# A change to a kernel

A Trainium2 kernel in Tile. Each change is traced through the code before it is run; then its result is given, and at the end why.

## The inputs

From the reference program:

~~~python
D_MODEL = 1024
BATCH = 1
SEQ = 2048
DEPTH = 1
HEAD_DIM = 64
A_HEADS = 4
A_VDIM = 2 * HEAD_DIM
B_HEADS = 8
B_KV_HEADS = 2
B_GROUP = B_HEADS // B_KV_HEADS
IDX_HEADS = 8
IDX_DIM = 64
TOPK_MAX = 256
N_BUCKETS = 32
MAX_DISTANCE = 128
D_FF = 2816
CONV_W = 3
Q_BLOCK = 128
EPS = 1e-6
MIX_WIDTH = A_HEADS * A_VDIM + B_HEADS * HEAD_DIM
IN_SIZES = (A_HEADS * 2 * HEAD_DIM, A_HEADS * 2 * HEAD_DIM, A_HEADS * A_VDIM,
            B_HEADS * HEAD_DIM, B_KV_HEADS * HEAD_DIM, B_KV_HEADS * HEAD_DIM,
            IDX_HEADS * IDX_DIM, IDX_DIM, IDX_HEADS)
IN_COLS = sum(IN_SIZES)
kernel_name = 'hybrid_diffattn_dsa_convffn_block'
_drawn_inputs = setup_inputs
def setup_inputs(seed: int = 0) -> dict:
    key = jax.random.key(seed)
    ks = jax.random.split(key, 24)
    f32 = jnp.float32
    def nrm(k, shape, s):
        return jax.random.normal(k, shape, f32) * s
    L = DEPTH
    return {
        'x': nrm(ks[0], (BATCH, SEQ, D_MODEL), 1.0),
        'c': nrm(ks[1], (BATCH, D_MODEL), 1.0),
        'w_ada': nrm(ks[2], (L, D_MODEL, 6 * D_MODEL), 0.5 * D_MODEL ** -0.5),
        'b_ada': nrm(ks[3], (L, 6 * D_MODEL), 0.01),
        'g_attn': 1.0 + nrm(ks[4], (L, D_MODEL), 0.01),
        'w_in': nrm(ks[5], (L, D_MODEL, IN_COLS), D_MODEL ** -0.5),
        'q_norm_a': 1.0 + nrm(ks[6], (L, HEAD_DIM), 0.01),
        'k_norm_a': 1.0 + nrm(ks[7], (L, HEAD_DIM), 0.01),
        'q_norm_b': 1.0 + nrm(ks[8], (L, HEAD_DIM), 0.01),
        'k_norm_b': 1.0 + nrm(ks[9], (L, HEAD_DIM), 0.01),
        'lam_vecs': nrm(ks[10], (L, 4, HEAD_DIM), 0.1),
        'subln_a': 1.0 + nrm(ks[11], (L, A_VDIM), 0.01),
        'w_out': nrm(ks[12], (L, MIX_WIDTH, D_MODEL), MIX_WIDTH ** -0.5),
        'g_ffn': 1.0 + nrm(ks[13], (L, D_MODEL), 0.01),
        'w_up': nrm(ks[14], (L, D_MODEL, 2 * D_FF), D_MODEL ** -0.5),
        'conv_w': nrm(ks[15], (L, CONV_W, 2 * D_FF), CONV_W ** -0.5),
        'conv_b': nrm(ks[16], (L, 2 * D_FF), 0.01),
        'w_down': nrm(ks[17], (L, D_FF, D_MODEL), D_FF ** -0.5),
        'rel_bias': nrm(ks[18], (N_BUCKETS, A_HEADS + B_HEADS), 0.5),
    }
def setup_inputs(seed=0):
    import zlib
    import numpy as np
    out = dict(_drawn_inputs(seed))
    spreads = {}
    factors = {'b_ada': 4.817,
     'g_attn': 8.0,
     'q_norm_a': 8.0,
     'k_norm_a': 8.0,
     'q_norm_b': 8.0,
     'k_norm_b': 8.0,
     'lam_vecs': 6.337,
     'subln_a': 8.0,
     'g_ffn': 8.0,
     'conv_b': 8.0,
     'rel_bias': 3.213}
    for name, (base, spread) in spreads.items():
        noise = np.random.default_rng([zlib.crc32(name.encode()), seed]).standard_normal(out[name].shape)
        drawn = base * np.exp(spread * noise) if base else spread * noise
        out[name] = __import__('jax').numpy.asarray(drawn.astype(out[name].dtype))
    for name, factor in factors.items():
        out[name] = (out[name] * factor).astype(out[name].dtype)
    return out
~~~

## The kernel

This version passes the check below. Parts that the changes do not touch are left out, as marked.

~~~python
import itertools
import math
from contextlib import ExitStack
import numpy as np
import concourse.bass as bass
import concourse.tile as tile
from concourse import mybir
from concourse._compat import with_exitstack
from concourse.masks import make_identity
F32 = mybir.dt.float32
F16 = mybir.dt.float16
BF16 = mybir.dt.bfloat16
I32 = mybir.dt.int32
AF = mybir.ActivationFunctionType
ALU = mybir.AluOpType
AX = mybir.AxisListType
PSUM = bass.MemoryType.PSUM
DRAM = bass.MemoryType.DRAM
P = 128
T = 2048
D = 1024
KD = D // P
TT = 512
NT = T // TT
NB = T // P
FF = 2816
NFC = FF // P
IN_COLS = 2888
TOPK = 256
EPS = 1e-6
NEG = -1e30
NEGS = -1e38
BIG = 2.0 ** 100
LAM0 = 0.8 - 0.6 * math.exp(-0.3 * 0)
EXPM = 0x7F800000
GROUPS = [
# ... lines 37 to 39 left out
    ("bm", [(2048, 256), (2816, 72)]),
    ("av", [(1024, 512)]),
    ("iq", [(2304, 512)]),
]
FK = [1, 1, 1, 1.2, 1, 1]
OA, OB = .5, 1
E0 = [0, .1, .1, 1, 0, .5, 0, .4, .7, .7, 1]
PRI0, PRA0, PRB0 = 0, 0, 0
PRI, PRA, PRB = 0, 0, 0
EV = 0
RESTN = 4 + 13 * 9 + 37 + 11 * 5
SMALL = 6
SHORT = 8
ORDER = [4, 5, 3, 0, 1, 2]
NE = 4
BUFS = dict(r2k=7, sq=2, wst=4, k4=4, big=4, ring=10, nb=5, q=4, qi=2, ki=2, hl=3, pT=4, f2k=8, g=12, wu=3, mask=2)
ATT0 = dict(big=6, ring=4, nb=5, q=4, ki=1, hl=3, pT=3)
N0 = 100
R_REST = 0.75
R_FIRST = 0.2
RUNS = [(0, 2), (2, 2), (4, 4), (8, 4), (12, 2), (14, 2)]
IW = [(0, .5), (0, .5), (.5, 1.8), (2, 2.8), (3, 3.8), (4, 4.8)]
def bucket_starts():
    n = np.arange(1, 512, dtype=np.float32)
    large = 16 + (np.log(n / np.float32(16)) / np.float32(math.log(8.0)) * np.float32(16)).astype(np.int32)
    large = np.minimum(large, 31)
    return [int(n[np.argmax((large >= b) & (n >= 16))]) for b in range(17, 32)]
@with_exitstack
def block_kernel(ctx: ExitStack, tc, x, c, w_ada, b_ada, g_attn, w_in, q_norm_a, k_norm_a, q_norm_b, k_norm_b,
                 lam_vecs, subln_a, w_out, g_ffn, w_up, conv_w, conv_b, w_down, rel_bias, out, dbg=None, stop=None):
    nc = tc.nc
    dbg = dbg or {}
    x2, out2 = x[0], out[0]
    V, S, G, PE = nc.vector, nc.scalar, nc.gpsimd, nc.tensor
    GE = G
    consts = ctx.enter_context(tc.tile_pool(name="consts", bufs=1))
    small = ctx.enter_context(tc.tile_pool(name="small", bufs=SMALL))
    dram = ctx.enter_context(tc.tile_pool(name="dram", bufs=1, space=DRAM))
    def mm_ps(name="mm", w=512):
        return psum.tile([P, 512], F32, name=name, tag="mm", bufs=PSB["mm"])[:, :w]
    def tp_ps(name="tp"):
        tag = "tp" if "tp" in PSB else "mm"
        return psum.tile([P, 512], F32, name=name, tag=tag, bufs=PSB[tag])
    idf = consts.tile([P, P], F32, name="idf")
    make_identity(nc, idf)
    ones_b = consts.tile([P, P], BF16, name="ones_b")
    V.memset(ones_b, 1.0)
    mhalf = consts.tile([P, 8], F32, name="mhalf")
    V.memset(mhalf, -0.5)
    def column(name, n=1):
        return consts.tile([P, n], F32, name=name)
    def stiny(name, n=1, dt=F32):
        return small.tile([P, n], dt, name=name)
    def pow2_floor(out_, in_):
        V.tensor_scalar(out_.bitcast(I32), in_.bitcast(I32), EXPM, None, op0=ALU.bitwise_and)
    def pow2_inv(out_, in_, e):
        V.tensor_scalar(out_.bitcast(I32), in_.bitcast(I32), -1.0, float((254 + e) << 23), op0=ALU.mult, op1=ALU.add)
    def all_max(pool, out_, in_):
        m = pool.tile([P, P], F32, name="am_b", bufs=2)
        V.tensor_copy(m, in_.to_broadcast([P, P]))
        pm = tp_ps("am")
        PE.transpose(pm[:, :P], m, idf)
        V.tensor_reduce(out_, pm[:, :P], op=ALU.max, axis=AX.X, apply_absolute_value=True)
    def woven(*gens):
        live = [[g_, 0.0, float(w_)] for g_, w_ in gens]
        while live:
            e = min(live, key=lambda a: a[1] / a[2])
            try:
                y_ = next(e[0])
                e[1] += y_
                yield y_
            except StopIteration:
                live.remove(e)
    def until_none(g_):
        for y_ in g_:
            if y_ is None:
                return
            yield y_
    def sooner(n_, g_):
        while True:
            with tc.high_priority(n_):
                y_ = next(g_, False)
            if y_ is False:
                return
            yield y_
    def weave(*gens):
        for _ in woven(*gens):
            pass
    def pipeline(units):
# ... lines 129 to 131 left out
        while True:
            if not done:
                u = next(it, None)
                done = u is None
                if not done:
                    hist.insert(0, list(u))
            if done:
                hist.insert(0, [])
            hist = hist[:4]
            live = [u_[i] for i, u_ in enumerate(hist) if i < len(u_)][::-1]
            if not live:
                return
            while live:
# ... lines 145 to 149 left out
    convT = consts.tile([P, 4, 44], F32, name="convT")
    gvec = consts.tile([P, 64], F32, name="gvec")
    gaT, gfT, baT = gvec[:, 0:8], gvec[:, 8:16], gvec[:, 16:64]
    sc = column("sc", 8)
    ones = consts.tile([P, P], F32, name="ones")
    V.memset(ones, 1.0)
    def vec_setup(pool):
        rows = pool.tile([88, P], F32, name="rows", tag="rows", bufs=1)[0:72]
# ... lines 158 to 164 left out
        cT = pool.tile([P, 8], F32, name="cT")
        V.tensor_copy(cT, pt[:, 0:8])
        th = pool.tile([P, 8], F32, name="sc_th")
# ... lines 168 to 170 left out
    def conv_setup(pool):
        for half in range(2):
            crow = pool.tile([88, P], F32, name="crow", tag="rows", bufs=1)
            for jj in range(2):
                j = 2 * half + jj
                src = conv_w[0, j] if j < 3 else conv_b[0]
                keep(nc.sync.dma_start(crow[44 * jj:44 * jj + 44], src.rearrange("(n p) -> n p", p=P)))
            pt = tp_ps()
            PE.transpose(pt[:, :88], crow, idf[:88, :88])
            V.tensor_copy(convT[:, 2 * half:2 * half + 2, :].rearrange("p a b -> p (a b)"), pt[:, :88])
            yield 0.5
    modT = consts.tile([P, 48], F32, name="modT")
    rows_of = {}
    keep = tc.keep_in_program_order
    anchor = {}
    def set_anchor(bi):
        anchor[bi.ins.engine] = bi.ins
    def hold(bi):
        tc.add_manual_dep(bi.ins, anchor0[bi.ins.engine].name,
                          mybir.DependencyInfo(mybir.DependencyClass.NoSync, mybir.DependencyReason.DATA), reason="order")
    pacing = False
    def pace(bi):
        if pacing and bi.ins.engine in anchor:
            tc.add_manual_dep(bi.ins, anchor[bi.ins.engine].name,
                              mybir.DependencyInfo(mybir.DependencyClass.NoSync, mybir.DependencyReason.DATA), reason="order")
    def ada_load(pool, g, kk):
        if g < 2 and kk == 0:
            wt = pool.tile([P, 2, D], F32, name="wst", tag="wp", bufs=2)
        else:
            wt = pool.tile([P, 2, D], F32, name="wst", bufs=BUFS["wst"])
        nc.sync.dma_start(wt, w_ada[0, kk * P:(kk + 2) * P, g * D:(g + 1) * D].rearrange("(k p) n -> p k n", p=P))
        return wt
    def ada_column(g, pm):
        V.tensor_tensor(modT[:, g * 8:(g + 1) * 8], pm[:, :8], baT[:, g * 8:(g + 1) * 8], op=ALU.add)
    def ada(pool, g):
        acc = pool.tile([P, D], F32, name="ada_acc", tag={1: "wp", 2: "row", 5: "row"}.get(g, "acc"), bufs=2 if g == 1 else 1)
        row = g in (2, 5)
        if row:
            V.memset(acc, 0.0)
            nc.sync.dma_start(acc[0:1], b_ada[0:1, g * D:(g + 1) * D])
        for kk in range(0, 8, 2):
            wt = ada_load(pool, g, kk)
            for k in range(2):
                s = sc[:, kk + k:kk + k + 1]
                if kk + k == 0 and not row:
                    V.tensor_scalar(acc, wt[:, k], s, None, op0=ALU.mult)
                else:
                    V.scalar_tensor_tensor(acc, wt[:, k], s, acc, op0=ALU.mult, op1=ALU.add)
            yield 1
        for _ in range(8 if g > 2 else 0):
            yield 1
        if row:
            for h in range(2):
                hs = slice(h * 512, (h + 1) * 512)
                pm = mm_ps()
                PE.matmul(pm, ones, acc[:, hs], start=True, stop=True)
                V.tensor_copy(acc[:, hs], pm)
            rows_of[g] = acc
            return
        pm = tp_ps()
        for j in range(8):
            PE.matmul(pm[:, j:j + 1], acc[:, j * P:(j + 1) * P], ones[:, 0:1], start=True, stop=True)
        ada_column(g, pm)
    def h_scale(pool, name, gT, g0):
# ... lines 235 to 251 left out
    def w_load(pool, src):
        nk = src.shape[0] // P // 2
        tiles = []
        for i in range(2):
            tiles.append(pool.tile([P, nk, src.shape[1]], F32, name="wst", bufs=BUFS["wst"]))
            nc.sync.dma_start(tiles[i], src[i * nk * P:(i + 1) * nk * P].rearrange("(k p) n -> p k n", p=P))
        return tiles
    def scale_of(mx, s, inv):
        V.tensor_scalar(mx, mx, 1e-30, None, op0=ALU.max)
        e = stiny("prep_e", 1, I32)
        V.tensor_scalar(e, mx.bitcast(I32), 23, None, op0=ALU.logical_shift_right)
        V.tensor_scalar(e, e, -1.0, 409.0, op0=ALU.mult, op1=ALU.add)
        V.tensor_scalar(s.bitcast(I32), e, 1, 23, op0=ALU.logical_shift_right, op1=ALU.logical_shift_left)
        pow2_inv(inv, s, 0)
    def prep(pool, tiles, dst, w, inv, s_out=None, n2_out=None, done=None, held=False, gain=None):
        nk = tiles[0].shape[1]
        step = max(1, 1024 // w)
        pn = psum.tile([P, 512], F32, name="pn", tag="pn", bufs=2)
        prev = None
        pieces = [(i, k0, min(nk, k0 + step)) for i in range(len(tiles)) for k0 in range(0, nk, step)]
        ss = None if n2_out is not None else stiny("prep_ss", 8)
        def sums():
            sq, i, k0, k1 = prev
            for k in range(k0, k1):
                PE.matmul(pn[:, :w], ones_b, sq[:, k - k0], start=(i + k == 0), stop=(i == 1 and k == nk - 1))
        for n_, (i, k0, k1) in enumerate(pieces):
            src = tiles[i][:, k0:k1, :w]
            if gain is not None:
                for k in range(k1 - k0):
                    pace(GE.tensor_tensor(src[:, k], src[:, k], gain, op=ALU.mult))
            sq = pool.tile([P, step, w], BF16, name="prep_sq", tag="sq", bufs=BUFS["sq"])
            q_ = S.activation(sq[:, :k1 - k0], src, AF.Square, accum_out=None if ss is None else ss[:, n_:n_ + 1])
            if held:
                hold(q_)
                held = False
            else:
                pace(q_)
            if ss is None:
                if prev:
                    sums()
                prev = (sq, i, k0, k1)
            yield 1
        yield 1
        mx = n2_out if n2_out is not None else stiny("prep_mx")
        if ss is None:
            sums()
            V.tensor_reduce(mx, pn[:, :w], op=ALU.max, axis=AX.X)
        else:
            PE.matmul(pn[:, :len(pieces)], ones, ss[:, :len(pieces)], start=True, stop=True)
            V.tensor_reduce(mx, pn[:, :len(pieces)], op=ALU.add, axis=AX.X)
        s = s_out if s_out is not None else stiny("prep_s")
        scale_of(mx, s, inv)
        for i, k0, k1 in pieces:
            hi, lo = dst(i)(0), dst(i)(1)
            if len(hi.shape) == 4:
                for c_ in range(k0, k1):
                    src = tiles[i][:, :, c_ * P:(c_ + 1) * P]
                    pace(S.activation(hi[:, :, c_], src, AF.Copy, scale=s))
                    pace(V.scalar_tensor_tensor(lo[:, :, c_], src, s, hi[:, :, c_], op0=ALU.mult, op1=ALU.subtract))
            else:
                src = tiles[i][:, k0:k1, :w]
                pace(S.activation(hi[:, k0:k1], src, AF.Copy, scale=s))
                pace(V.scalar_tensor_tensor(lo[:, k0:k1], src, s, hi[:, k0:k1], op0=ALU.mult, op1=ALU.subtract))
            if done and k1 == nk:
                done(i)
            yield 1
    def rms_rows(xt, n, xn, junk):
        ss = stiny("h_ss", 8)
        for b in range(n):
            S.activation(junk, xt[b], AF.Square, accum_out=ss[:, b:b + 1])
        V.tensor_scalar(ss[:, 0:n], ss[:, 0:n], 1.0 / D, EPS, op0=ALU.mult, op1=ALU.add)
        G.tensor_tensor(ss[:, 4:4 + n], ss[:, 0:n], mhalf[:, 0:n], op=ALU.pow)
        for b in range(n):
            V.tensor_scalar(xn[b], xt[b], ss[:, 4 + b:5 + b], None, op0=ALU.mult)
    def h_chunk(pool, xn, k, gp, sp, hT, c0, tag, bufs):
        pt = tp_ps()
        n = len(xn) * P
        for b, x_ in enumerate(xn):
            PE.transpose(pt[:, b * P:(b + 1) * P], x_[:, k * P:(k + 1) * P], idf)
        hf = pool.tile([P, TT], F32, name="h_f", tag=tag, bufs=bufs)
        a = S.activation(hf[:, :n], pt[:, :n], AF.Identity, scale=gp[:, k:k + 1], bias=sp[:, k:k + 1])
        V.tensor_copy(hT[:, 0, k, c0:c0 + n], hf[:, :n])
        b = V.tensor_tensor(hT[:, 1, k, c0:c0 + n], hf[:, :n], hT[:, 0, k, c0:c0 + n], op=ALU.subtract)
        return a, b
    def acc3(ps, a, b, nk, k0=0, first=True, last=True):
        for k in range(k0, k0 + nk):
            PE.matmul(ps, a(0, k), b(0, k), start=(first and k == k0), stop=False)
            PE.matmul(ps, a(0, k), b(1, k), start=False, stop=False)
            PE.matmul(ps, a(1, k), b(0, k), start=False, stop=(last and k == k0 + nk - 1))
    def split(hi, lo, src, scale):
        S.activation(hi, src, AF.Copy, scale=scale)
        V.scalar_tensor_tensor(lo, src, scale, hi, op0=ALU.mult, op1=ALU.subtract)
    VS = 2.0 ** -14
    QS = 2.0 ** 12
    PB = 14
    inv_in = column("inv_in", 6)
    eps_in = column("eps_in", 6)
    def gain(pool, name, qg, kg):
        t = pool.tile([P, 2], F32, name=name + "_t")
# ... lines 351 to 365 left out
    ka_s = [dram.tile([P, 4, 4, 256], F16, name=f"ka_s{t}") for t in range(NT)]
    va_s = [dram.tile([P, 4, 4, 256], F16, name=f"va_s{t}") for t in range(NT)]
    kb_s = [dram.tile([P, 2, 4, 256], F16, name=f"kb_s{t}") for t in range(NT)]
    vb_s = [dram.tile([P, 2, 4, 128], F16, name=f"vb_s{t}") for t in range(NT)]
    ki_s = [dram.tile([P, 4, 256], F16, name=f"ki_s{t}") for t in range(NT)]
    qa_s = [dram.tile([P, 2048], F16, name=f"qa_s{b}") for b in range(NB)]
    qb_s = [dram.tile([P, 1024], F16, name=f"qb_s{b}") for b in range(NB)]
    qi_s = [dram.tile([P, 4, 1024], F16, name=f"qi_s{t}") for t in range(NT)]
    ot_s = [dram.tile([P, KD, 4, 2, P], F16, name=f"ot_s{t}") for t in range(NT)]
    iw_all = consts.tile([P, NB, 8], F32, name="iw_all")
    def width(g):
        return sum(n for _, n in GROUPS[g][1])
    def w_in_load(pool, g):
        tiles = [pool.tile([P, 4, 512], F32, name="win", bufs=2) for _ in range(2)]
        for i in range(2):
            o = 0
            for c0, n in GROUPS[g][1]:
                nc.sync.dma_start(tiles[i][:, :, o:o + n],
                                  w_in[0, i * 512:(i + 1) * 512, c0:c0 + n].rearrange("(k p) n -> p k n", p=P))
                o += n
        return tiles
    def w_in_first(pool, g, wg, tiles):
        w = width(g)
        sg = stiny("sg")
        yield from prep(pool, tiles, lambda i: lambda hl: wg[:, hl, 4 * i:4 * i + 4, :w], w, inv_in[:, g:g + 1],
                        s_out=sg, held=(g == ORDER[1]))
        ee = eps_in[:, g:g + 1]
        V.tensor_scalar(ee, sg, sHa, None, op0=ALU.mult)
        V.tensor_tensor(ee, ee, ee, op=ALU.mult)
        V.tensor_scalar(ee, ee, EPS, None, op0=ALU.mult)
    def head_norm(pool, ps, g, nh, out_, rep=1):
        sq = pool.tile([P, 512], F32, name="hn_sq", tag="h_f", bufs=2)
        S.activation(sq[:, :nh * 64], ps[:, :nh * 64], AF.Square)
        t = stiny("hn_t", 8)
        V.tensor_reduce(t[:, :nh], sq[:, :nh * 64].rearrange("p (h d) -> p h d", d=64), op=ALU.add, axis=AX.X)
        V.tensor_scalar(t[:, :nh], t[:, :nh], 1.0 / 64, eps_in[:, g:g + 1], op0=ALU.mult, op1=ALU.add)
        r = stiny("hn_r", 8)
        G.tensor_tensor(r[:, :nh], t[:, :nh], mhalf[:, :nh], op=ALU.pow)
        src = ps[:, :nh * 64].rearrange("p (h d) -> p h d", d=64)
        if rep == 2:
            V.tensor_tensor(out_, src[:, :, None, :].to_broadcast([P, nh, 2, 64]),
                            r[:, :nh, None, None].to_broadcast([P, nh, 2, 64]), op=ALU.mult)
        else:
            V.tensor_tensor(out_, src, r[:, :nh, None].to_broadcast([P, nh, 64]), op=ALU.mult)
    bt = {}
    def proj_unit(pool, t, g, b, wg, hT):
        name, w, blk = GROUPS[g][0], width(g), 4 * t + b
        d = {}
        def mm():
            ps = mm_ps(w=w)
            acc3(ps, lambda hl, k: hT[:, hl, k, b * P:(b + 1) * P], lambda hl, k: w_at(wg, hl, k, slice(0, w)), KD)
            if name == "av":
                va = pool.tile([P, 4, 2, P], F16, name="p_va", tag="r2k", bufs=BUFS["r2k"])
                split(va[:, :, 0, :], va[:, :, 1, :], ps.rearrange("p (h e) -> p h e", h=4), VS)
                nc.sync.dma_start(va_s[t][:, :, b], va.rearrange("p h l e -> p h (l e)"))
            elif name == "aq":
                d["qn"] = pool.tile([P, 8, 2, 64], F32, name="qn", tag="k4", bufs=BUFS["k4"])
                head_norm(pool, ps, g, 8, d["qn"], rep=2)
            elif name in ("ak", "bq"):
                d["qn"] = pool.tile([P, 8, 64], F32, name="kn", tag="kn", bufs=2)
                head_norm(pool, ps, g, 8, d["qn"])
            else:
                qn = d["qn"] = pool.tile([P, 3, 2, 64], F32, name="bn", tag="kn", bufs=2)
                V.tensor_copy(qn[:, 2], ps[:, None, 256:320].to_broadcast([P, 2, 64]))
                V.tensor_copy(iw_all[:, blk], ps[:, 320:328])
                if b == 0:
                    bt["v"] = pool.tile([P, 2, 4, 128], F16, name="p_vb", tag="r2k", bufs=BUFS["r2k"])
                    bt["k"] = pool.tile([P, 2, 4, 256], F16, name="p_kb", tag="k4", bufs=BUFS["k4"])
                    bt["i"] = pool.tile([P, 4, 256], F16, name="p_ki", tag="r2k", bufs=BUFS["r2k"])
# ... lines 435 to 441 left out
        def post():
            qn = d.get("qn")
            if name == "aq":
                for half in range(2):
                    qa = pool.tile([P, 4, 2, P], F16, name="p_qa", tag="r2k", bufs=BUFS["r2k"])
# ... lines 447 to 451 left out
            elif name in ("ak", "bq"):
# ... lines 453 to 455 left out
                kt = pool.tile([P, 4, 2, P], F16, name="p_kt", tag="r2k", bufs=BUFS["r2k"])
# ... lines 457 to 464 left out
            elif name == "bm":
                pt = tp_ps()
                for j in range(3):
                    PE.transpose(pt[:, j * P:(j + 1) * P], qn[:, j].rearrange("p r d -> p (r d)"), idf)
                kb, ki = d["k"][:, :, b], d["i"][:, b]
                split(kb[:, :, 0:P], kb[:, :, P:2 * P], pt[:, 0:256].rearrange("p (g q) -> p g q", g=2), gb_c)
                split(ki[:, 0:128], ki[:, 128:256], pt[:, 256:384], VS)
                if b == 3:
                    nc.sync.dma_start(kb_s[t], d["k"])
# ... lines 474 to 476 left out
    def iq_unit(pool, t, pr, wg, hT):
        def mm():
            ps = mm_ps()
            acc3(ps, lambda hl, k: w_at(wg, hl, k, slice(pr * P, (pr + 1) * P)), lambda hl, k: hT[:, hl, k, :], KD)
            qi = pool.tile([P, 4, 2, P], F16, name="p_qi", tag="r2k", bufs=BUFS["r2k"])
            for r in range(2):
                rs = slice(r * 64, r * 64 + 64)
                split(qi[rs, :, r, :], qi[64 - r * 64:128 - r * 64, :, r, :],
                      ps[rs].rearrange("p (b q) -> p b q", b=4), VS)
            nc.sync.dma_start(qi_s[t][:, :, 2 * pr * P:2 * pr * P + 2 * P], qi.rearrange("p b h q -> p b (h q)"))
            yield 5
        return [mm()]
    hTs = {}
    hT_s = {t: dram.tile([P, 2, KD, TT], F16, name=f"hT_s{t}") for t in (0, NT - 1)}
    def h_tile(pool, t, old=None):
        hTs.pop(old, None)
        hTs[t] = pool.tile([P, 2, KD, TT], F16, name="hT", bufs=3)
        if old is not None:
            nc.sync.dma_start(hTs[t], hT_s[t])
    def h_units(pool, t):
        h_tile(pool, t)
        for b0 in (0, 2):
            xt = []
            for b in range(4 * t + b0, 4 * t + b0 + 2):
                xt.append(pool.tile([P, D], F32, name="xt", tag="k4", bufs=BUFS["k4"]))
                nc.sync.dma_start(xt[-1], x2[b * P:(b + 1) * P])
            yield xt
            def one(k):
                if k == 0:
                    junk = pool.tile([P, D], BF16, name="junk", tag="kn", bufs=2)
                    rms_rows(xt, 2, xt, junk)
                    yield 0.5
                for bi in h_chunk(pool, xt, k, gpa, spa, hTs[t], b0 * P, "h_f", 2):
                    set_anchor(bi)
                yield 0.3
            for k in range(KD):
                yield [one(k)]
    def w_at(wg, hl, k, cols):
        return wg[k // 4][:, hl, k % 4, cols] if isinstance(wg, list) else wg[:, hl, k, cols]
    def proj_unit_of(pool, t, g, b, wg):
        return iq_unit(pool, t, b, wg, hTs[t]) if g == 5 else proj_unit(pool, t, g, b, wg, hTs[t])
    def wg_tile(pool):
        return pool.tile([P, 2, KD, 512], F16, name="wg", bufs=2)
    def first_units(pool, pool2, wg):
        def unit(n_, t, b):
            return proj_unit_of(pool, t, ORDER[n_], b, wgs[n_])
        def tile_(n_, t):
            for b in range(4):
                yield unit(n_, t, b)
        def prepare(n_):
            wgs[n_] = wg_tile(pool)
            yield [w_in_first(pool2, ORDER[n_], wgs[n_], tiles.pop(n_))]
            if n_ + 1 < 6:
                tiles[n_ + 1] = w_in_load(pool2, ORDER[n_ + 1])
        wgs = {0: wg}
        tiles = {1: w_in_load(pool2, ORDER[1])}
        for t in range(NT):
            hu = h_units(pool, t + 1) if t + 1 < NT else None
            for b in range(4):
                if hu and b in (0, 2):
                    next(hu)
                yield unit(0, t, b)
                if (t, b) == (0, 3):
                    nc.sync.dma_start(hT_s[0], hTs[0])
                    yield from prepare(1)
                if hu and b in (1, 3):
                    for _ in range(KD):
                        yield next(hu)
            if t == NT - 2:
                yield None
        hTs.pop(0)
        nc.sync.dma_start(hT_s[NT - 1], hTs[NT - 1])
        order = list(range(NT))
        for n_ in range(1, 4):
            order.reverse()
            for t in order:
                yield from tile_(n_, t)
                if t == order[0]:
                    yield from prepare(n_ + 1)
                    h_tile(pool, order[-1], t)
        yield from tile_(4, 0)
        yield from tile_(4, 1)
        yield from prepare(5)
        if EV == 1:
            yield from tile_(4, 2)
        if EV == 2:
            yield from tile_(4, 2)
            yield from tile_(5, 0)
            h_tile(pool, NT - 1, 0)
            yield None
        yield None
        if EV < 2:
            yield from tile_(5, 0)
            h_tile(pool, NT - 1, 0)
            yield None
        for n_, t in (((5, 1), (4, 2), (5, 2), (4, 3), (5, 3)) if not EV else ((5, 1), (5, 2), (4, 3), (5, 3))):
            yield from tile_(n_, t)
    wo_s = dram.tile([P, 2, KD, 2, 512], F16, name="wo_s")
    wu_s = [dram.tile([P, 4, 2, KD, P], F16, name=f"wu_s{g}") for g in range(11)]
    wd_s = [dram.tile([P, NFC, 2, 512], F16, name=f"wd_s{h}") for h in range(2)]
    inv_wo, inv_wu, inv_wd = column("inv_wo", 2), column("inv_wu", 11), column("inv_wd", 11)
    n2_wu = column("n2_wu", 11)
    def prep_rest(pool, todo):
        def to_dram(tiles, shape, view, dram_of, w, **kw):
            out_ = {}
            def dst(i):
                if i not in out_:
                    out_[i] = pool.tile(shape, F16, name="wp", bufs=2)
                return lambda hl: view(out_[i], hl)
            return prep(pool, tiles, dst, w, done=lambda i: dram_of(i, out_[i]), **kw)
        def wo_load(g):
            return w_load(pool, w_out[0, :, g * 512:(g + 1) * 512])
        def wo_(g, tiles):
            return to_dram(tiles, [P, 4, 2, 512], lambda o, hl: o[:, :, hl],
                           lambda i, o: nc.sync.dma_start(wo_s[:, g, 4 * i:4 * i + 4], o), 512,
                           inv=inv_wo[:, g:g + 1], held=(g == 0), gain=rows_of[2][:, g * 512:(g + 1) * 512])
        def wu_load(g):
            return w_load(pool, w_up[0, :, g * 512:(g + 1) * 512])
        def wu_(g, tiles):
            return to_dram(tiles, [P, 4, 2, 4, P], lambda o, hl: o[:, :, hl].rearrange("p c k n -> p k c n"),
                           lambda i, o: nc.sync.dma_start(wu_s[g][:, :, :, 4 * i:4 * i + 4], o), 512,
                           inv=inv_wu[:, g:g + 1], n2_out=n2_wu[:, g:g + 1])
        def wd_load(g):
            t = pool.tile([P, 2, D], F32, name="wst", bufs=BUFS["wst"])
            nc.sync.dma_start(t, w_down[0, 2 * g * P:2 * (g + 1) * P].rearrange("(k p) n -> p k n", p=P))
            return [t]
        def wd_(g, tiles):
            def out_(i, o):
                for h in range(2):
                    nc.sync.dma_start(wd_s[h][:, 2 * g:2 * g + 2], o[:, :, :, h * 512:(h + 1) * 512])
            return to_dram(tiles, [P, 2, 2, D], lambda o, hl: o[:, :, hl], out_, D, inv=inv_wd[:, g:g + 1],
                           gain=rows_of[5])
        ahead = None
        for f, g in todo + [(None, 0)]:
            load, work_ = dict(wo=(wo_load, wo_), wu=(wu_load, wu_), wd=(wd_load, wd_)).get(f, (None, None))
            tiles = load(g) if f else None
            if ahead:
                yield from ahead[0](*ahead[1:])
            ahead = (work_, g, tiles)
    nbt_s = dram.tile([12, P, 2 * P], F32, name="nbt_s")
    nlam, gam, eps_o = column("nlam"), column("gam"), column("eps_o")
    sub_c, ob_c, o_inv = column("sub_c"), column("ob_c"), column("o_inv")
    cmask = consts.tile([P, P], F32, name="cmask")
    cws = consts.tile([P, 3, 44], F32, name="cws")
    sgh, isH = column("sgh"), column("isH")
    sgk, inv_y = column("sgk", 11), column("inv_y")
    halo = consts.tile([P, 44, 2], F32, name="halo")
    def attn_biases(pool):
        V.memset(cmask, 0.0)
        G.affine_select(cmask, cmask, pattern=[[-1, P]], compare_op=ALU.is_ge, fill=NEGS, base=0, channel_multiplier=1)
        W = 384
        tmp = pool.tile([32, 3, W], F32, name="b_tmp", tag="wst", bufs=BUFS["wst"])
        rel, bk, rv = tmp[:, 0], tmp[:, 1], tmp[:12, 2]
        G.iota(rel, pattern=[[-1, W]], base=255, channel_multiplier=0, allow_small_or_imprecise_dtypes=True)
        pidx = pool.tile([32, 1], F32, name="b_pidx")
# ... lines 632 to 636 left out
        rb = pool.tile([32, 12], F32, name="b_rb")
        r31 = pool.tile([32, 12], F32, name="b_r31")
# ... lines 639 to 641 left out
        skew = dram.tile([12, P, W], F32, name="skew")
        pm = tp_ps("pb")[:12, :W]
        PE.matmul(pm, rb, bk, start=True, stop=True)
        up = pool.tile([12, 3], F32, name="b_up")
# ... lines 646 to 656 left out
    def attn_scales(pool, scratch):
# ... lines 658 to 681 left out
        sl = pool.tile([P, 1], F32, name="subl")
# ... lines 683 to 728 left out
    def chunks(n):
        out_, c0 = [], 0
        while c0 < n:
            out_.append((c0, min(n, c0 + 512)))
            c0 += 512
        return out_
    def s_ps(w, tag="s"):
        return psum.tile([P, 512], F32, name=tag, tag=tag, bufs=PSB[tag])[:, :w]
    part = {}
    def big(n):
        w = 512 if n <= 512 else 1024 if n <= 1024 else T
        at = part["at"] if part.get("w") == w else XW
        if at == XW:
            part.update(w=w, at=0, tile=X.tile([P, XW], F32, name="big", tag="big", bufs=BUFS["big"]))
            at = 0
        part["at"] = at + w
        return part["tile"][:, at:at + w]
    def ring(name, src, w=256):
        r = X.tile([P, 4, 256], F16, name=name, tag="ring", bufs=BUFS["ring"])
        nc.sync.dma_start(r[:, :, :w], src)
        return r
    def nb_tile(name="nb"):
        return X.tile([P, 2 * P], F32, name=name, tag="nb", bufs=BUFS["nb"])
    def q_tile(name, src, tag="q"):
        q = X.tile([P, 8 if tag == "qi" else 4, P], F16, name=name, tag=tag, bufs=BUFS[tag])
        n = src.shape[1] // P
        nc.sync.dma_start(q[:, 0:n].rearrange("p h q -> p (h q)"), src)
        return q
    def logits(ps, l, c0, c1, n, near, far, mx, nm):
        f = min(c1, max(c0, n - 256))
        for a0, a1 in ((c0, f), (f, c1)):
            if a1 <= a0:
                continue
            src, acc = ps[:, a0 - c0:a1 - c0], mx[:, nm:nm + 1]
            if a0 >= n - 256:
                V.tensor_tensor_reduce(l[:, a0:a1], src, near[:, 256 - (n - a0):256 - (n - a1)], 1.0, -3e38,
                                       op0=ALU.add, op1=ALU.max, accum_out=acc)
            elif far is None:
                V.tensor_scalar(l[:, a0:a1], src, 1.0, None, op0=ALU.mult, op1=ALU.max, accum_out=acc)
            else:
                V.tensor_tensor_reduce(l[:, a0:a1], src, far[:, a0:a1], 1.0, -3e38, op0=ALU.add, op1=ALU.max,
                                       accum_out=acc)
            nm += 1
        return nm
    def weights_v(d, i, src, scale, pv):
        queue = []
        for b0 in range(0, i + 1, 4):
            b1 = min(b0 + 4, i + 1)
            w = (b1 - b0) * P
            hl = X.tile([P, 1024], F16, name="hl", bufs=BUFS["hl"])
            split(hl[:, :w], hl[:, w:2 * w], src[:, b0 * P:b1 * P], scale)
            pp = X.tile([P, 8, P], F16, name="pT", bufs=BUFS["pT"])
            nc.sync.dma_start(pp[:, :2 * (b1 - b0)], hl[:, :2 * w], transpose=True)
            queue.append((pp, b0, b1))
            if len(queue) > LAG:
                pv(*queue.pop(0))
            yield (b1 - b0) * 0.15
        while queue:
            yield 0.1
            pv(*queue.pop(0))
    def a_units(b0, nb_):
        t = b0 // 4
        for h in range(4):
            ks = [ring("ka", ka_s[tt][:, h]) for tt in range(t + 1)]
            vs = [ring("va", va_s[tt][:, h]) for tt in range(t + 1)]
            nb = nb_tile()
            nc.sync.dma_start(nb, nbt_s[h])
            for i in range(b0, b0 + nb_):
                if i % 2 == 0:
                    os_ = X.tile([P, 2, P], F32, name="oas", bufs=2)
                yield a_unit(t, h, i, i - 1 if i % 2 else None, ks, vs, nb, os_[:, i % 2], os_)
    def a_unit(t, h, i, first, ks, vs, nb, out_, os_):
        n = (i + 1) * P
        d = {}
        def s1():
            qt = q_tile("qa", qa_s[i][:, h * 512:(h + 1) * 512])
            d["L"], d["sum"] = [], stiny("a_sum", 2)
            for cc in range(2):
                l = big(n)
                d["L"].append(l)
                mx = stiny("a_mx", 5)
                nm = 0
                for c0, c1 in chunks(n):
# ... lines 812 to 814 left out
                    PE.matmul(ps, qt[:, 2 * cc + 1], rhs, start=False, stop=True)
                    nm = logits(ps, l, c0, c1, n, nb, None, mx, nm)
                    yield (c1 - c0) / 960 + 0.15
                m = stiny("a_m")
# ... lines 819 to 821 left out
        def s2():
# ... lines 823 to 831 left out
            def pv(pp, b0, b1):
                for j in range(b0, b1):
                    v = vs[j // 4][:, j % 4]
                    hi, lo = pp[:, j - b0], pp[:, b1 - 2 * b0 + j]
                    PE.matmul(po[:, 0:256], hi, v, start=(j == 0), stop=False)
                    PE.matmul(po[:, 0:128], lo, v[:, 0:128], start=False, stop=(j == i))
            yield from weights_v(d, i, L[0], gam, pv)
            o = X.tile([P, 2, P], F32, name="oa", bufs=2)
# ... lines 840 to 845 left out
            G.tensor_tensor(ss[:, 3:4], ss[:, 2:3], mhalf[:, 0:1], op=ALU.pow)
            V.tensor_scalar(out_, o[:, 0], ss[:, 3:4], None, op0=ALU.mult)
        def s3():
            n_ = i - first + 1
            pt = s_ps(n_ * P)
            for j in range(n_):
                PE.transpose(pt[:, j * P:(j + 1) * P], os_[:, j], idf)
            ot = X.tile([P, 2, 2, P], F16, name="ota", bufs=1)
            pt = pt.rearrange("p (b q) -> p b q", q=P)
            split(ot[:, :, 0], ot[:, :, 1], pt, sub_c)
            nc.sync.dma_start(ot_s[t][:, h, first % 4:first % 4 + n_], ot)
            yield 0.5
        return [s1(), s2()] if first is None else [s1(), s2(), s3()]
    mask_s = {i: dram.tile([P, (i + 1) * P], BF16, name=f"mask_s{i}") for i in range(2, NB)}
    def att_i(b0, nb_):
        t = b0 // 4
        for b1 in range(max(b0, 2), b0 + nb_, 2):
            blks = [b1, b1 + 1]
            scs, mks, qis = [], [], []
            for i in blks:
                scs.append(X.tile([P, XW], F32, name="sc", bufs=2))
                mks.append(X.tile([P, XW], BF16, name="mask", bufs=2))
                qis.append(q_tile("qi", qi_s[i // 4][:, i % 4], "qi"))
            rl = X.tile([P, 2, 512], F32, name="relu", tag="junk", bufs=1)
            nr = 0
            for c in range(t + 1):
                ki = X.tile([P, 4, 256], F16, name="ki", bufs=BUFS["ki"])
                nc.sync.dma_start(ki, ki_s[c])
                for j, i in enumerate(blks):
                    n = (i + 1) * P
                    sc_, qi = scs[j], qis[j]
                    c0, c1 = c * 512, min(c * 512 + 512, n)
                    if c1 <= c0:
                        continue
                    kk = ki[:, 0:(c1 - c0) // P]
                    for h in range(8):
                        ps = s_ps(c1 - c0, "si")
                        PE.matmul(ps, qi[:, h], kk[:, :, 0:P], start=True, stop=False)
                        PE.matmul(ps, qi[:, h], kk[:, :, P:2 * P], start=False, stop=True)
                        w = iw_all[:, i, h:h + 1]
                        if h == 0:
# ... lines 887 to 897 left out
            st = X.tile([P, 4, 2], I32, name="sel", bufs=2)
            K, M, C, FL = st[:, 0], st[:, 1], st[:, 2], st[:, 3]
            cf = X.tile([P, 4, 2], F32, name="self", bufs=2)
            cnt, thr, tf, fl = cf[:, 0], cf[:, 1], cf[:, 2], cf[:, 3]
            ns = [(i + 1) * P for i in blks]
            junk = X.tile([P, XW], BF16, name="cjunk", tag="junk", bufs=1)
# ... lines 904 to 907 left out
            def count(j, op, src):
                V.tensor_scalar(junk[:, :ns[j]], src[j][:, :ns[j]], C[:, j:j + 1].bitcast(F32), None, op0=op,
                                op1=ALU.add, accum_out=cnt[:, j:j + 1])
            def flip(j=0, j1=2):
                V.tensor_scalar(M[:, j:j1], M[:, j:j1], -2 ** 31, None, op0=ALU.bitwise_xor)
# ... lines 913 to 917 left out
            for bit in range(30, -1, -1):
                for j in range(2):
                    if j == 0 and (bit > 15 or b0 < SHORT):
                        count(j, ALU.is_ge, mks if bit > 15 else scs)
                    else:
# ... lines 923 to 925 left out
                V.scalar_tensor_tensor(K, FL, bit, K, op0=ALU.logical_shift_left, op1=ALU.bitwise_or)
                if bit == 16 and b0 >= SHORT:
                    flip(0, 1)
                    V.memset(thr[:, 0:1], 2.0 * TOPK - 0.5 - ns[0])
# ... lines 930 to 946 left out
            for j, i in enumerate(blks):
                n = ns[j]
                th_, mk = Cf[:, j:j + 1], mks[j]
                cs = X.tile([P, XW], F16, name="cs", tag="junk", bufs=1)
# ... lines 951 to 957 left out
    def b_units(b0, nb_):
        t = b0 // 4
        for g in range(2):
            ks = [ring("kb", kb_s[tt][:, g]) for tt in range(t + 1)]
            vs = [ring("vb", vb_s[tt][:, g], 128) for tt in range(t + 1)]
            nbs = []
            for r in range(4):
# ... lines 965 to 970 left out
    def b_pairs(b0, nb_):
        for p0 in range(b0, b0 + nb_, 2):
            yield from pipeline(b_units(p0, 2))
            yield None
    def b_unit(t, g, b, r, ks, vs, nb, st):
# ... lines 976 to 978 left out
        def s1():
            if r == 0:
                st["q"] = q_tile("qb", qb_s[i][:, g * 512:(g + 1) * 512])
                st["o"] = X.tile([P, 4, 64], F32, name="ob", bufs=2)
                if i >= 2:
                    st["m"] = X.tile([P, XW], BF16, name="mask_in", bufs=BUFS["mask"])
                    nc.sync.dma_start(st["m"][:, :n], mask_s[i])
            near = nb
            if i >= 2:
                near = nb_tile("nbm")
                G.tensor_tensor(near, nb, st["m"][:, n - 256:n], op=ALU.add)
            l = d["l"] = big(n)
            mx = stiny("b_mx", 5)
            nm = 0
            for c0, c1 in chunks(n):
                ps = s_ps(c1 - c0)
                kk = ks[c0 // 512][:, 0:(c1 - c0) // P]
                PE.matmul(ps, st["q"][:, r], kk[:, :, 0:P], start=True, stop=False)
                PE.matmul(ps, st["q"][:, r], kk[:, :, P:2 * P], start=False, stop=True)
                nm = logits(ps, l, c0, c1, n, near, st.get("m"), mx, nm)
                yield (c1 - c0) / 960 + 0.15
            m = d["m"] = stiny("b_m", 3)
# ... lines 1001 to 1003 left out
        def s2():
# ... lines 1005 to 1007 left out
            def pv(pp, b0, b1):
                for j in range(b0, b1):
                    v = vs[j // 4][:, j % 4]
                    hi, lo = pp[:, j - b0], pp[:, b1 - 2 * b0 + j]
                    PE.matmul(po[:, 0:128], hi, v[:, 0:128], start=(j == 0), stop=False)
                    PE.matmul(po[:, 0:64], lo, v[:, 0:64], start=False, stop=(j == i))
            yield from weights_v(d, i, d["l"], 2.0 ** PB, pv)
            tmp = X.tile([P, 64], F32, name="obt", bufs=2)
            S.activation(tmp, po[:, 64:128], AF.Copy, scale=m[:, 2:3])
            V.scalar_tensor_tensor(st["o"][:, r], po[:, 0:64], m[:, 2:3], tmp, op0=ALU.mult, op1=ALU.add)
        def s3():
            pt = s_ps(512)
            for j in range(2):
                PE.transpose(pt[:, j * P:(j + 1) * P], st["o"][:, 2 * j:2 * j + 2].rearrange("p r e -> p (r e)"), idf)
            ot = X.tile([P, 2, 2, P], F16, name="otb", bufs=2)
            split(ot[:, :, 0], ot[:, :, 1], pt[:, 0:256].rearrange("p (k q) -> p k q", k=2), ob_c)
            nc.sync.dma_start(ot_s[t][:, 4 + 2 * g:6 + 2 * g, b].rearrange("p k l q -> p k (l q)"),
                              ot.rearrange("p k l q -> p k (l q)"))
            yield 0.5
        return [s1(), s2(), s3()] if r == 3 else [s1(), s2()]
    x1_s = [[dram.tile([TT, D], F32, name=f"x1_s{t}_{v}") for v in range(2)] for t in range(NT)]
    def f2k(name, w=TT):
        return Z.tile([P, TT + 2], F32, name=name, tag="f2k", bufs=BUFS["f2k"])[:, :w]
    def g_tile(name, shape, dt=F16):
        return Z.tile(shape, dt, name=name, tag="g", bufs=BUFS["g"])
    def out_proj(bs, nb_, hT):
        ots = []
        t = bs // 4
        for k in range(KD):
            o = g_tile("ot", [P, 4, 2, P])
            ots.append(o)
        for b0 in range(0, nb_, 2):
            if b0:
                yield None
            for k in range(KD):
                nc.sync.dma_start(ots[k][:, b0:b0 + 2], ot_s[t][:, k, bs % 4 + b0:bs % 4 + b0 + 2])
            x1, xn = {}, []
            for half in range(2):
                hs = slice(half * 512, half * 512 + 512)
                ps = [mm_ps(), mm_ps()]
                for k0 in range(0, KD, 2):
                    wo = Z.tile([P, 2, 2, 512], F16, name="wo", tag="wu", bufs=BUFS["wu"])
                    nc.sync.dma_start(wo, wo_s[:, half, k0:k0 + 2])
                    for j in range(2):
                        acc3(ps[j], lambda hl, k: ots[k][:, b0 + j, hl], lambda hl, k: wo[:, k - k0, hl], 2, k0,
                             first=(k0 == 0), last=(k0 == KD - 2))
                    yield 2.6
                for j in range(2):
                    rows = slice((bs % 4 + b0 + j) * P, (bs % 4 + b0 + j + 1) * P)
                    xt = f2k("xt3")
                    nc.sync.dma_start(xt, x2[(bs + b0 + j) * P:(bs + b0 + j + 1) * P, hs])
                    x_ = x1[j, half] = f2k("x1")
                    V.scalar_tensor_tensor(x_, ps[j], inv_wo[:, half:half + 1], xt, op0=ALU.mult, op1=ALU.add)
                    nc.sync.dma_start(x1_s[t][0][rows, hs], x_)
            ss = stiny("h2_ss", 8)
            junk = f2k("junk2").bitcast(BF16)[:, 0:512]
            for j in range(2):
                for half in range(2):
# ... lines 1066 to 1072 left out
            yield 3
            for k in range(KD):
                pt = tp_ps()
                for j in range(2):
                    PE.transpose(pt[:, j * P:(j + 1) * P], x1[j, k // 4][:, (k % 4) * P:(k % 4 + 1) * P], idf)
                hf = f2k("hf3", 256)
                S.activation(hf, pt[:, :256], AF.Identity, scale=gpf[:, k:k + 1], bias=spf[:, k:k + 1])
                cs = slice(b0 * P, b0 * P + 256)
                V.tensor_copy(hT[:, 0, k, cs], hf)
                V.tensor_tensor(hT[:, 1, k, cs], hf, hT[:, 0, k, cs], op=ALU.subtract)
                yield 0.3
    def ffn(b0, nb_):
        t, n = b0 // 4, nb_ * P
        rows = slice(b0 % 4 * P, b0 % 4 * P + n)
        hT = Z.tile([P, 2, KD, TT], F16, name="h2T", bufs=1)
        yield from out_proj(b0, nb_, hT)
        for hf_ in range(2):
            g = []
            for c_ in range(11 * hf_, 11 * hf_ + 11):
                ab = []
                for q in range(2):
                    cc = c_ + 22 * q
                    wu = Z.tile([P, 2, KD, P], F16, name="wu", tag="wu", bufs=BUFS["wu"])
                    nc.sync.dma_start(wu, wu_s[cc // 4][:, cc % 4])
                    ps = mm_ps(w=n)
                    acc3(ps, lambda hl, k: wu[:, hl, k], lambda hl, k: hT[:, hl, k, :n], KD)
                    ut = f2k("ut", n + 2)
                    G.tensor_copy(ut[:, 0:2], halo[:, cc])
                    S.activation(ut[:, 2:], ps, AF.Copy)
                    a = f2k("ua", n)
                    S.activation(a, ps, AF.Identity, scale=cws[:, 2, cc:cc + 1], bias=convT[:, 3, cc:cc + 1])
                    V.scalar_tensor_tensor(a, ut[:, 1:n + 1], cws[:, 1, cc:cc + 1], a, op0=ALU.mult, op1=ALU.add)
# ... lines 1105 to 1115 left out
            for j0 in range(0, nb_, 2):
                for half in range(2):
# ... lines 1118 to 1123 left out
                    for k0 in range(0, 11, 2):
                        k1 = min(11, k0 + 2)
                        wd = Z.tile([P, 2, 2, 512], F16, name="wd", tag="wu", bufs=BUFS["wu"])
# ... lines 1127 to 1138 left out
        live = {n_: [g_, float(w_), 0.0, t0, t1, after] for n_, (g_, w_, t0, t1, after) in parts.items()}
        def due(n_):
            p_ = live[n_]
            return p_[3] + (p_[4] - p_[3]) * min(1.0, p_[2] / max(1, p_[1]))
# ... lines 1143 to 1153 left out
    def fill():
        nonlocal Z
        with tc.tile_pool(name="ffn", bufs=1) as Z:
            for run in RUNS:
                yield from ffn(*run)
                yield None
# ... lines 1160 to 1168 left out
    Z = None
    LAG = 2
    PSB = dict(mm=3, tp=3, pn=2)
    with tc.tile_pool(name="early", bufs=1) as pool:
        with tc.tile_pool(name="psum1", bufs=1, space=PSUM) as psum, tc.tile_pool(name="early2", bufs=1) as pool2:
# ... lines 1174 to 1188 left out
            def rest():
                attn_biases(pool2)
                yield from ada(pool2, 2)
                yield from prep_rest(pool2, [("wo", 0), ("wo", 1)])
                yield from woven((prep_rest(pool2, [("wu", g) for g in range(11)]), 11 * 9),
                                 (itertools.chain(ada(pool2, 5), conv_setup(pool2)), 13))
                yield from woven((prep_rest(pool2, [("wd", g) for g in range(11)]), 11 * 5),
                                 (itertools.chain(ada(pool2, 3), ada(pool2, 4)), 24))
# ... lines 1197 to 1209 left out
            scratch = pool2.tile([P, D], F32, name="scratch", tag="acc", bufs=1)
            attn_scales(pool2, scratch)
            ffn_setup(pool2, scratch)
        PSB = dict(mm=2, tp=1, s=2, si=2, o=1)
        bufs = dict(BUFS)
        BUFS.update(ATT0)
        XW = 512
        with tc.tile_pool(name="psum1b", bufs=1, space=PSUM) as psum, tc.tile_pool(name="att0", bufs=1) as X:
            ci, ca, cb = work[0]
            bg = sooner(PRB0, b_pairs(*RUNS[0]))
            timeline(dict(M=(pipeline(until_none(fu)), 20, E0[0] * N0, E0[1] * N0, ()),
                          N=(pipeline(fu), 132, E0[2] * N0, E0[3] * N0, ("M",)),
# ... lines 1222 to 1228 left out
    PSB = dict(mm=2, s=3, si=2, o=1)
    XW = T
    part.clear()
    with tc.tile_pool(name="psum2", bufs=1, space=PSUM) as psum, tc.tile_pool(name="att", bufs=1) as X:
        fl = fill()
        parts = {}
        def pos(u):
            u = min(max(u, 0), len(RUNS) - .001)
            return ats[int(u)] + (u - int(u)) * (ats[int(u) + 1] - ats[int(u)])
        def fpos(r):
            a = ats[r + 1]
            b = ats[r + 2] if r + 2 < len(ats) else a + 200
            return a, a + FK[r] * (b - a)
# ... lines 1242 to 1262 left out
_INS = ['x', 'c', 'w_ada', 'b_ada', 'g_attn', 'w_in', 'q_norm_a', 'k_norm_a', 'q_norm_b', 'k_norm_b', 'lam_vecs',
        'subln_a', 'w_out', 'g_ffn', 'w_up', 'conv_w', 'conv_b', 'w_down', 'rel_bias']
def kernel(**inputs):
# ... lines 1266 to 1270 left out
    for name in _INS:
        a = np.ascontiguousarray(inputs[name])
        arrays[f"in_{name}_dram"] = a
        args.append(nc.dram_tensor(f"in_{name}_dram", a.shape, mybir.dt.from_np(a.dtype), kind="ExternalInput").ap())
    args.append(nc.dram_tensor("out_0_dram", (1, T, D), F32, kind="ExternalOutput").ap())
# ... lines 1276 to 1280 left out
~~~

## The check

Each version is built for the chip and then run in the instruction-level simulator with its race detector on. The run must end, and the outputs must be finite and agree with the reference within bounds. A version can fail by a data race, a semaphore race, a deadlock, NaN or inf, wrong values, a read of memory that it has not written, or a refusal by the build. The simulator fills memory that was never written with NaN and refuses most reads of bytes that still belong to an earlier tile. Tile gives a tile its slot at its first write; tiles of one tag take their slots in the order in which the code first writes them, while other ready work may be reordered; a deadlock over slots is found when the kernel is built.

## Change 1, to the kernel above

~~~diff
--- before.py
+++ after.py
@@ -52,7 +52,8 @@
 SHORT = 8
 ORDER = [4, 5, 3, 0, 1, 2]
 NE = 4
-BUFS = dict(r2k=7, sq=2, wst=4, k4=4, big=4, ring=10, nb=5, q=4, qi=2, ki=2, hl=3, pT=4, f2k=8, g=12, wu=3, mask=2)
+NHT = 4
+BUFS = dict(wp=1, r2k=5, sq=2, wst=4, k4=3, big=4, ring=10, nb=5, q=4, qi=2, ki=2, hl=3, pT=4, f2k=8, g=12, wu=3, mask=2)
 ATT0 = dict(big=6, ring=4, nb=5, q=4, ki=1, hl=3, pT=3)
 N0 = 100
 R_REST = 0.75
@@ -194,8 +195,8 @@
             tc.add_manual_dep(bi.ins, anchor[bi.ins.engine].name,
                               mybir.DependencyInfo(mybir.DependencyClass.NoSync, mybir.DependencyReason.DATA), reason="order")
     def ada_load(pool, g, kk):
-        if g < 2 and kk == 0:
-            wt = pool.tile([P, 2, D], F32, name="wst", tag="wp", bufs=2)
+        if g < BUFS["wp"] and kk == 0:
+            wt = pool.tile([P, 2, D], F32, name="wst", tag="wp", bufs=BUFS["wp"])
         else:
             wt = pool.tile([P, 2, D], F32, name="wst", bufs=BUFS["wst"])
         nc.sync.dma_start(wt, w_ada[0, kk * P:(kk + 2) * P, g * D:(g + 1) * D].rearrange("(k p) n -> p k n", p=P))
@@ -203,7 +204,7 @@
     def ada_column(g, pm):
         V.tensor_tensor(modT[:, g * 8:(g + 1) * 8], pm[:, :8], baT[:, g * 8:(g + 1) * 8], op=ALU.add)
     def ada(pool, g):
-        acc = pool.tile([P, D], F32, name="ada_acc", tag={1: "wp", 2: "row", 5: "row"}.get(g, "acc"), bufs=2 if g == 1 else 1)
+        acc = pool.tile([P, D], F32, name="ada_acc", tag={0: "acc", 3: "acc", 4: "acc"}.get(g, "row"), bufs=1)
         row = g in (2, 5)
         if row:
             V.memset(acc, 0.0)
@@ -489,8 +490,10 @@
     hTs = {}
     hT_s = {t: dram.tile([P, 2, KD, TT], F16, name=f"hT_s{t}") for t in (0, NT - 1)}
     def h_tile(pool, t, old=None):
+        if NHT == 4 and old is not None:
+            return
         hTs.pop(old, None)
-        hTs[t] = pool.tile([P, 2, KD, TT], F16, name="hT", bufs=3)
+        hTs[t] = pool.tile([P, 2, KD, TT], F16, name="hT", bufs=NHT)
         if old is not None:
             nc.sync.dma_start(hTs[t], hT_s[t])
     def h_units(pool, t):
@@ -537,15 +540,17 @@
                     next(hu)
                 yield unit(0, t, b)
                 if (t, b) == (0, 3):
-                    nc.sync.dma_start(hT_s[0], hTs[0])
+                    if NHT < 4:
+                        nc.sync.dma_start(hT_s[0], hTs[0])
                     yield from prepare(1)
                 if hu and b in (1, 3):
                     for _ in range(KD):
                         yield next(hu)
             if t == NT - 2:
                 yield None
-        hTs.pop(0)
-        nc.sync.dma_start(hT_s[NT - 1], hTs[NT - 1])
+        if NHT < 4:
+            hTs.pop(0)
+            nc.sync.dma_start(hT_s[NT - 1], hTs[NT - 1])
         order = list(range(NT))
         for n_ in range(1, 4):
             order.reverse()
@@ -581,7 +586,7 @@
             out_ = {}
             def dst(i):
                 if i not in out_:
-                    out_[i] = pool.tile(shape, F16, name="wp", bufs=2)
+                    out_[i] = pool.tile(shape, F16, name="wp", bufs=BUFS["wp"])
                 return lambda hl: view(out_[i], hl)
             return prep(pool, tiles, dst, w, done=lambda i: dram_of(i, out_[i]), **kw)
         def wo_load(g):
~~~

### Trace

1. Hunks in order.
 - `BUFS` gains `wp=1`; `r2k` goes 7→5, `k4` 4→3; `NHT = 4` is new.
 - `ada_load`: tag `wp` only for g=0, kk=0, with one slot. The kk=0 tile of g=1 moves to tag `wst`.
 - `ada`: the accumulator of g=1 moves from `wp` to `row`; g=0, 3, 4 stay in `acc`, and 2, 5 stay in `row`.
 - `h_tile`: returns at once when `old` is given; tag `hT` has 4 slots.
 - `first_units`: the spills to `hT_s` and the `hTs.pop(0)` are skipped.
 - `to_dram`: `wp` tiles have one slot.

2. Does every lookup of `hTs[t]` still find a written tile? `h_units(pool, t)` calls `h_tile(pool, t)` with `old=None`. That runs `hTs.pop(None, None)`, which removes nothing, and then makes the tile. `first_units` calls `h_units(pool, t + 1)` for t=0, 1, 2, giving hT 1, 2, 3. Tile 0 comes from omitted lines, and unit(0, 0, b) needed it before the change too. Four tiles with four slots means no hT slot is ever reused.

3. The later trips: n_=1 reverses `order` to 3,2,1,0 and, after t=3, calls `h_tile(pool, 0, 3)`. In the old code that dropped 3 and reloaded 0. Now it returns, and `hTs[0]` still holds the original written by `h_chunk`. n_=2 runs 0,1,2,3 and n_=3 runs 3,2,1,0, all on resident tiles. `tile_(4,0)`, `tile_(5,0)` and the final list (5,1),(4,2),(5,2),(4,3),(5,3) likewise read original tiles. The old reload copied the same F16 bytes back, so the values are the same.

4. Is the DRAM scratch `hT_s` read unwritten? Its only reader is `nc.sync.dma_start(hTs[t], hT_s[t])`, now behind the early return, and its writers are under `if NHT < 4`. It has no access left at all, so no unwritten read arises.

5. One slot of `wp` in `prep`: can tile i=1 wait for tile i=0 while i=0 waits for i=1? `pieces` runs all of i=0 before i=1, and `dst(i)` creates the tile only when that i is reached. For 512 columns, step=2 and nk=4: pieces (0,0,2),(0,2,4),(1,0,2),(1,2,4). After (0,2,4), `if done and k1 == nk: done(i)` issues the store of tile 0, its last reader. Only then does piece (1,0,2) ask for a slot. The store needs nothing from i=1, so the slot comes free. The 4-D `wu` view follows the same sequence, and `wd_` has a single tile per call. The next call's i=0 waits for the preceding store, traced earlier.

6. Does the woven `ada(5)` load create a cycle through `wst`? Current prep holds two slots and the lookahead two, so ada's tile waits for a release. `tiles[0]` is released by the i=0 rescale, which needs only the `wp` slot of the preceding, already traced store. With weights 99 against 13, roughly one ada step falls in a prep of about nine steps. Should a second ada tile come, it may take the first one's slot, or that of `tiles[1]`, which needs the store of `wp` tile 0; that store is ready work, and ready work can be scheduled past a load that still lacks a slot. Closed by `done(i)` preceding the next `dst`.

7. `ada(1)` in `row`. Its `acc` is first written by `V.tensor_scalar(acc, wt[:, k], s, ...)` at kk=0, k=0, since `row` the flag is false for g=1. The full [P, D] is written before accumulation. Its last readers are the eight matmuls with `ones[:, 0:1]`. `ada(2)` then writes the same slot by `V.memset(acc, 0.0)`, which Tile holds until those matmuls finish. The dictionary `{0,3,4: "acc"}` sends 5 to `row`, after `rows_of[2]` is last read as gain in wo prep, which precedes the woven part of `rest`. The calls of `ada` for 0 and 1 are in omitted lines; nothing printed makes them follow `ada(2)`.

8. `ada_load` for g=1, kk=0 now takes `wst`: 3 tiles for g=0, 4 for g=1, over 4 slots. Every tile is read by the two vector steps traced straight after its load, so slots recycle in order.

9. `k4` with 3 slots. In the first phase `xt` takes two per half: A0, A1, then B0 prefetches and B1 waits for A0. The eight `one(k)` units of half A are yielded before the next `next(hu)`, so A's last reads are traced before B1's write. In bm, one `p_kb` per t spans four units, and the next t's makes two. At the change to the following group, the last `p_kb` plus two `qn` make three, and `p_kb` goes with its store at b=3. No three holders wait for a fourth.

10. `r2k` with 5 slots. bm holds `p_vb` and `p_ki` over four units; two neighbouring t's make four. The other groups hold one or two tiles, each ended by a store. In the change from bm, two held plus two `p_qa` is four. Some lines of `post` and `proj_unit` are left out; the printed lifetimes leave a slot.

11. Space while both early pools are open: `hT` adds 2·8·512·2 = 16384 B. Savings are `r2k` 2·2048 = 4096, `k4` 4096 and `wp` 8192, sum 16384. Net zero; `row` already had one 4096 B slot, and tag `wst` is unchanged.

12. Space with `att0` open: `early` is 8192 B larger and `early2` is closed. `att0` in printed tiles: big 12288, ring 8192, nb 5120, q 4096, qi 4096, ki 2048, hl 6144, pT 6144, sc 4096, mask 2048, mask_in 2048, junk 4096, oas 2048, oa 2048, ota 1024, ob 2048, otb 2048, obt 512, sel/self 128: 70272 B. New `early2`: win 16384, wst 32768, wp 8192, row 4096, acc 4096, rows 512, sq 4096: 70144 B before its small tiles (`cT`, `sc_th`, `b_rb`, `b_r31`, `subl` and others). The two peaks are about equal, so the second does not visibly pass the first, whose size has not changed. Tiles in omitted lines leave a small doubt on either side.

13. `BUFS.update(ATT0)` has no `wp`, `r2k` or `k4`, so these keep one count within a tag. `wp` tiles are all 8192 B ([P,2,D] F32, [P,4,2,512], [P,4,2,4,P] and [P,2,2,D] F16).

14. Weighing: nothing printed fails. The riskiest new access is the i=1 write into the only `wp` slot, closed by `done(i)` storing tile 0 before `dst(1)` is called. What remains is space in `att0` and hidden call order of `ada(1)`. The forecast is that the version will pass.

Verdict before the run: it passes the check (chance of passing: 83 in 100).

### Result

The version passed the check.

## Why change 1 passed

A near version deadlocked:

~~~text
DeadlockException: Deadlock detected!
Tile ada_acc_1546 (needed by I-1547, InstMemset from kernel.py::210) is waiting for a slot of tag 'row' of pool 'early2' (bufs=1); all of that tag's slots are held by ada_acc_601.
Tile xt_454 (needed by I-455, InstDMACopy from kernel.py::505) is waiting for a slot of tag 'k4' of pool 'early' (bufs=3); all of that tag's slots are held by xt_222, xt_224, xt_452.
Tile ada_acc_279 (needed by I-282, InstTensorScalarPtr from kernel.py::217) is waiting for a slot of tag 'wp' of pool 'early2' (bufs=1); all of that tag's slots are held by wst_280.
[cut]
~~~

From that version to this one:

~~~diff
--- before.py
+++ after.py
@@ -196,5 +196,5 @@
                               mybir.DependencyInfo(mybir.DependencyClass.NoSync, mybir.DependencyReason.DATA), reason="order")
     def ada_load(pool, g, kk):
-        if g < 2 and kk == 0:
+        if g < BUFS["wp"] and kk == 0:
             wt = pool.tile([P, 2, D], F32, name="wst", tag="wp", bufs=BUFS["wp"])
         else:
@@ -205,5 +205,5 @@
         V.tensor_tensor(modT[:, g * 8:(g + 1) * 8], pm[:, :8], baT[:, g * 8:(g + 1) * 8], op=ALU.add)
     def ada(pool, g):
-        acc = pool.tile([P, D], F32, name="ada_acc", tag={1: "wp", 2: "row", 5: "row"}.get(g, "acc"), bufs=BUFS["wp"] if g == 1 else 1)
+        acc = pool.tile([P, D], F32, name="ada_acc", tag={0: "acc", 3: "acc", 4: "acc"}.get(g, "row"), bufs=1)
         row = g in (2, 5)
         if row:
~~~

The easiest place to break was `ada(1)` once `wp` had one slot. Two of its tiles meet in one instruction: `V.tensor_scalar(acc, wt[:, k], s, ...)` is the first write of `acc` and a read of the kk=0 `wt`. Here the accumulator takes `row` through `{0: "acc", 3: "acc", 4: "acc"}.get(g, "row")`, and `if g < BUFS["wp"] and kk == 0` is false for g=1, so that weight tile takes `wst`.

In the near version both were `wp`. `acc` is created first, but a slot is given at the first write, and the weight's `dma_start` comes before the vector instruction. The message names the pair: `ada_acc_279`, needed by I-282, InstTensorScalarPtr, waits for `wp`, held by `wst_280`. The weight is released only after its readers, and the first of them is the instruction that waits, so nothing can move. The waits on `row` and `k4` are likely consequences.

The deciding rule, slot at first write, comes from the check's description; the message shows it at work. Either moved tile alone removes this pair; such a version was not run. Afterwards `wp` carries g=0's first weight and the `to_dram` tiles; the store of each of the latter is traced by `done(i)` before `dst` makes the next one.

On a chip. No chip run of this version is shown, and a pass in the simulator leaves that open.

The trace in hindsight. Steps 7 and 8 hold the deciding facts: the accumulator of g=1 in `row`, its kk=0 weight in `wst`. They checked full writes and recycling, without noting that one instruction needs both tiles at once. Step 14 ranked the i=1 `wp` tile riskiest; the near version's message instead names the `ada(1)` pair.

Recounted: `hT` adds 16384 B against 4096 + 4096 + 8192 saved; the two pool sums, 70272 and 70144 B, agree with the printed shapes.

Step 6 leaned on the check's rule that other ready work may be reordered. Steps 7, 10 and 12 met left-out lines, as stated there. The pass settles the doubts about space and about the hidden call order of `ada(1)`.

To carry over. When a tag is cut to one slot, look for an instruction that reads one tile of the tag while first writing another: the tile with the earlier first write, here the DMA's, holds the slot and the instruction can never start.
